# A change to a kernel

A Trainium2 kernel in Tile. Each change is traced through the code before it is run; then its result is given, and at the end why.

## The inputs

From the reference program:

~~~python
D_MODEL = 1024
BATCH = 1
SEQ = 512
DEPTH = 2
N_A = DEPTH // 2
N_B = DEPTH - N_A
H_A = 4
DK_A = D_MODEL // H_A
DV_A = 2 * DK_A
WIDTH_A = H_A * DV_A
CHUNK = 128
ROPE_BASE_A = 10000.0
H_B = 16
QK_NOPE = 128
QK_ROPE = 64
V_HEAD = 128
Q_LORA = 768
KV_LORA = 512
WIDTH_B = H_B * V_HEAD
Q_BLOCK = 128
ROPE_BASE_B = 10000.0
IN_A = H_A * DK_A * 2 + WIDTH_A + WIDTH_A
IN_B = Q_LORA + WIDTH_B
DEEPNORM_ALPHA = (2.0 * DEPTH) ** 0.25
DEEPNORM_BETA = (8.0 * DEPTH) ** -0.25
kernel_name = "yoco_retention_mla_gated_deepnorm"
_drawn_inputs = setup_inputs
def setup_inputs(seed: int = 0) -> dict:
    key = jax.random.key(seed)
    ks = jax.random.split(key, 16)
    nrm = jax.random.normal
    f32 = jnp.float32
    return {
        "x": nrm(ks[0], (BATCH, SEQ, D_MODEL), f32),
        "a_w_in": nrm(ks[1], (N_A, D_MODEL, IN_A), f32) * D_MODEL ** -0.5,
        "a_w_out": nrm(ks[2], (N_A, WIDTH_A, D_MODEL), f32) * (WIDTH_A ** -0.5 * DEEPNORM_BETA),
        "b_w_in": nrm(ks[3], (N_B, D_MODEL, IN_B), f32) * D_MODEL ** -0.5,
        "b_q_norm": 1.0 + 0.02 * nrm(ks[4], (N_B, Q_LORA), f32),
        "b_w_uq": nrm(ks[5], (N_B, Q_LORA, H_B * (QK_NOPE + QK_ROPE)), f32) * Q_LORA ** -0.5,
        "b_w_out": nrm(ks[6], (N_B, WIDTH_B, D_MODEL), f32) * (WIDTH_B ** -0.5 * DEEPNORM_BETA),
        "kv_w_down": nrm(ks[7], (D_MODEL, KV_LORA + QK_ROPE), f32) * D_MODEL ** -0.5,
        "kv_norm": 1.0 + 0.02 * nrm(ks[8], (KV_LORA,), f32),
        "kv_w_up": nrm(ks[9], (KV_LORA, H_B * (QK_NOPE + V_HEAD)), f32) * KV_LORA ** -0.5,
        "ln_g": 1.0 + 0.02 * nrm(ks[10], (DEPTH, D_MODEL), f32),
        "ln_b": 0.02 * nrm(ks[11], (DEPTH, D_MODEL), f32),
    }
def setup_inputs(seed=0):
    import zlib
    import numpy as np
    out = dict(_drawn_inputs(seed))
    spreads = {}
    factors = {'b_q_norm': 8.0, 'kv_norm': 8.0}
    for name, (base, spread) in spreads.items():
        noise = np.random.default_rng([zlib.crc32(name.encode()), seed]).standard_normal(out[name].shape)
        drawn = base * np.exp(spread * noise) if base else spread * noise
        out[name] = __import__('jax').numpy.asarray(drawn.astype(out[name].dtype))
    for name, factor in factors.items():
        out[name] = (out[name] * factor).astype(out[name].dtype)
    return out
~~~

## The kernel

This version passes the check below. Parts that the changes do not touch are left out, as marked.

~~~python
from contextlib import ExitStack
import concourse.bass as bass
import concourse.tile as tile
from concourse import mybir
from concourse.masks import make_identity
from concourse._compat import with_exitstack
F32 = mybir.dt.float32
BF16 = mybir.dt.bfloat16
F32R = mybir.dt.float32r
AF = mybir.ActivationFunctionType
ALU = mybir.AluOpType
P = 128
S = 512
D = 1024
NT = S // P
KX = D // P
H_A, DK_A, DV_A = 4, 256, 512
H_B, NOPE, ROPE, VH = 16, 128, 64, 128
QL, KVL = 768, 512
WARM = 9
NP = H_B // 2
ALPHA = (2.0 * 2) ** 0.25
SCALE_B = (NOPE + ROPE) ** -0.5
WC = 1024
EAGER = 7
LN_EPS, RMS_EPS = 1e-5, 1e-6
SC_AT = {3: (0, 0), 2: (1, 0), 0: (1, 384), 1: (2, 0)}
class Weights:
    def __init__(self, nc, stage, parts, ahead):
        self.nc, self.stage, self.parts, self.ahead = nc, stage, parts, ahead
        self.todo, self.ready, self.n, self.place = [], [], 0, {}
    def issue(self, between=None):
        nc = self.nc
        name, aps, n = self.todo.pop(0)
        st = self.stage.tile([P, WC], F32, tag="wst", name="wst")
        pool, th, tl = self.place[name].pop(0) if self.place.get(name) else (self.parts, "whi", "wlo")
        hi = pool.tile([P, WC], F32R, tag=th, name="whi")
        lo = pool.tile([P, WC], F32R, tag=tl, name="wlo")
        for j, ap in enumerate(aps if isinstance(aps, list) else [aps]):
            sl = slice(j * n, (j + 1) * n)
            if j and between:
                between()
            nc.sync.dma_start(st[:, sl], ap)
            nc.scalar.copy(hi[:, sl], st[:, sl])
            eng = nc.gpsimd if self.n % 3 == 2 and self.n > EAGER else nc.vector
            eng.tensor_tensor(out=lo[:, sl], in0=st[:, sl], in1=hi.bitcast(F32)[:, sl], op=ALU.subtract)
        self.n += 1
        self.ready.append((name, hi, lo))
    def get(self, name):
        while self.todo and len(self.ready) < 1 + self.ahead:
            self.issue()
        got, hi, lo = self.ready.pop(0)
        assert got == name, (got, name)
        return hi, lo
@with_exitstack
def trunk_kernel(ctx, tc, a):
    nc = tc.nc
    out = a["out"]
    const = ctx.enter_context(tc.tile_pool(name="const", bufs=1))
    keep = ctx.enter_context(tc.tile_pool(name="keep", bufs=1))
    wst = ctx.enter_context(tc.tile_pool(name="wst", bufs=2))
    wpt = ctx.enter_context(tc.tile_pool(name="wpt", bufs=4))
    psum = ctx.enter_context(tc.tile_pool(name="psum", bufs=8, space=bass.MemoryType.PSUM))
    def bank():
        return psum.tile([P, 512], F32, tag="ps", name="ps")
    def mm3(ps, l, r, start, stop):
        (lh, ll), (rh, rl) = l, r
        nc.tensor.matmul(ps, lhsT=lh, rhs=rh, start=start, stop=False)
        nc.tensor.matmul(ps, lhsT=lh, rhs=rl, start=False, stop=False)
        nc.tensor.matmul(ps, lhsT=ll, rhs=rh, start=False, stop=stop)
    def split(hi, lo, src):
        nc.scalar.copy(hi, src)
        nc.vector.tensor_tensor(out=lo, in0=src, in1=hi.bitcast(F32), op=ALU.subtract)
    W = Weights(nc, wst, wpt, 2)
    def w_a(key, tag, h):
        return [(f"{tag}{h}", a[key][4 * h + t], 1024) for t in range(4)]
    order = [("qk0", [a["w_qk0"][2 * c], a["w_qk0"][2 * c + 1]], 512) for c in range(KX // 2)]
    for h in range(H_A):
        order += w_a("w_v", "v", h) + w_a("w_g", "g", h)
        if h:
            order += w_a("w_ao", "o", h - 1)
        if h + 1 < H_A:
            order += [(f"qk{h + 1}", a["w_qk"][4 * h + t], 1024) for t in range(4)]
    order += w_a("w_ao", "o", H_A - 1)
    order += [("lat", a["w_lat"][t], 1024) for t in range(4)]
    order += [("ql0", a["w_ql0"][t], 1024) for t in range(4)]
    order += [("ql1", a["w_ql1"][t, :, 0:n], n) for t, n in ((0, 960), (1, 960), (2, 640))]
    def w_r(g):
        return [(f"r{g}", a["w_r"][2 * g + t], 768) for t in range(2)]
    def w_q(i):
        return [(f"q{i}", a["w_q"][i], 768)]
    def w_k(i):
        return [(f"k{i}", a["w_k"][i], 512)]
    def w_gb(i):
        return [(f"gb{i}", a["w_gb"][i], 1024)]
    def w_vb(p):
        return [(f"vb{p}", a["w_vb"][p], 1024)]
    def w_bo(p, half):
        return [(f"bo{p}.{half}", a["w_bo"][2 * p + half], 1024)]
    order += w_gb(0) + w_k(0) + w_r(0) + w_q(0) + w_vb(0)
# ... lines 101 to 118 left out
    W.todo = order
    r = keep.tile([P, NT, D], F32, tag="r", name="r")
    xTs = r.rearrange("p a b -> p (a b)")
    xTh = keep.tile([P, KX, S], F32R, tag="xTh", name="xTh")
    xTl = keep.tile([P, KX, S], F32R, tag="xTl", name="xTl")
    def load_xT(k):
        sl = slice(k * S, (k + 1) * S)
        nc.sync.dma_start(xTs[:, sl], a["xT"][:, sl])
        hi, lo = (t.rearrange("p a b -> p (a b)")[:, sl] for t in (xTh, xTl))
        if k == 0:
            nc.vector.tensor_copy(hi, xTs[:, sl])
            nc.vector.tensor_tensor(out=lo, in0=xTs[:, sl], in1=hi.bitcast(F32), op=ALU.subtract)
        else:
            split(hi, lo, xTs[:, sl])
    ident = const.tile([P, P], F32, tag="ident", name="ident")
    make_identity(nc, ident)
    g1 = keep.tile([P, D], F32, tag="lng", name="g1")
    b1 = keep.tile([P, D], F32, tag="lnb", name="b1")
    qg = keep.tile([P, QL], F32, tag="qg", name="qg")
    mhalf = const.tile([P, 1], F32, tag="mhalf", name="mhalf")
    nc.gpsimd.memset(mhalf, -0.5)
    warm = const.tile([P, 1], F32, tag="warm", name="warm")
    nc.scalar.copy(warm, mhalf)
    zero = keep.tile([P, 512], BF16, tag="kvg", name="zero")
    nc.vector.memset(zero, 0.0)
    ps_w = bank()
    for _ in range(WARM):
        nc.tensor.matmul(ps_w, lhsT=zero[:, :P], rhs=zero, start=True, stop=True)
    kvg = keep.tile([P, KVL], F32, tag="kvg", name="kvg")
    keep.tile([P, 96], F32, tag="fill", name="fill")
    for k in range(0, KX, 2):
        load_xT(k)
        W.issue(between=lambda: load_xT(k + 1))
    def xT(k, n=None):
        if n is None:
            return xTh[:, k, :], xTl[:, k, :]
        sl = slice(n * P, (n + 1) * P)
        return xTh[:, k, sl], xTl[:, k, sl]
    def rsqrt(pool, dst, src, mul, eps):
        t = pool.tile([P, 1], F32, tag="rs_t", name="rs_t", bufs=4)
        nc.vector.tensor_scalar(t, src, float(mul), float(eps), op0=ALU.mult, op1=ALU.add)
        nc.gpsimd.tensor_tensor(out=dst, in0=t, in1=mhalf, op=ALU.pow)
    def ln_stats(pool, n):
        st = pool.tile([P, 2, 6], F32, tag="ln_st", name="ln_st", bufs=4)
        for hf in range(2):
            nc.vector.bn_stats(st[:, hf, :], r[:, n, hf * 512 : (hf + 1) * 512])
        mv = pool.tile([P, 2], F32, tag="ln_mv", name="ln_mv", bufs=4)
        nc.vector.bn_aggr(mv, st.rearrange("p a b -> p (a b)"))
        rs = pool.tile([P, 1], F32, tag="ln_rs", name="ln_rs", bufs=4)
        rsqrt(pool, rs, mv[:, 1:2], 1.0, LN_EPS)
        return mv, rs
    def ln_apply(pool, n, g, b, stats, on_vector):
        mv, rs = stats
        halves = [slice(hf * 512, (hf + 1) * 512) for hf in range(2)]
        for sl in halves[:on_vector]:
            y = r[:, n, sl]
            nc.vector.scalar_tensor_tensor(out=y, in0=y, scalar=mv[:, 0:1], in1=g[:, sl], op0=ALU.subtract, op1=ALU.mult)
        for sl in halves[:on_vector]:
            y = r[:, n, sl]
            nc.vector.scalar_tensor_tensor(out=y, in0=y, scalar=rs, in1=b[:, sl], op0=ALU.mult, op1=ALU.add)
        if on_vector < 2:
            nm = pool.tile([P, 1], F32, tag="ln_nm", name="ln_nm", bufs=4)
            nc.vector.scalar_tensor_tensor(out=nm, in0=mv[:, 0:1], scalar=-1.0, in1=rs, op0=ALU.mult, op1=ALU.mult)
        for sl in halves[on_vector:]:
            y = r[:, n, sl]
            nc.scalar.activation(y, y, AF.Identity, scale=rs, bias=nm)
            nc.gpsimd.tensor_tensor(out=y, in0=y, in1=g[:, sl], op=ALU.mult)
            nc.gpsimd.tensor_tensor(out=y, in0=y, in1=b[:, sl], op=ALU.add)
    def x1T(k, n=None):
        sl = slice(0, S) if n is None else slice(n * P, (n + 1) * P)
        return x1h[:, k, sl], x1l[:, k, sl]
    def transposed(src, hi, lo, n, k0, nk):
        ps = bank()
        for k in range(nk):
            nc.tensor.transpose(out=ps[:, k * P : (k + 1) * P], in_=src[:, k * P : (k + 1) * P], identity=ident)
        sl = slice(n * P, (n + 1) * P)
        split(
            hi[:, k0 : k0 + nk, sl],
            lo[:, k0 : k0 + nk, sl],
            ps[:, : nk * P].rearrange("p (a b) -> p a b", b=P),
        )
    uv, qr, qn_, kn_, vb, pr, pT, ogb = {}, {}, {}, {}, {}, {}, {}, {}
    def x1_transposes(n):
        for c in range(2):
            transposed(r[:, n, c * 512 : (c + 1) * 512], x1h, x1l, n, 4 * c, 4)
    with tc.tile_pool(name="pa", bufs=1) as pa:
        cosA = pa.tile([P, S], F32, tag="cosA", name="cosA")
        sinA = pa.tile([P, S], F32, tag="sinA", name="sinA")
        decay = pa.tile([P, H_A, S], F32, tag="decay", name="decay")
        nc.sync.dma_start(cosA, a["cosA"])
        nc.sync.dma_start(sinA, a["sinA"])
        qk, vv, sT, gs, og, oT = {}, {}, {}, {}, {}, {}
        def proj_qk(h):
            first = {}
            if h == 0:
                for nm in ("q", "k"):
                    first[nm] = [bank(), bank()]
                for k in range(KX):
                    if k % 2 == 0:
                        wh, wl = W.get("qk0")
                    xh, xl = xT(k)
                    parts = ((wh, xh), (wh, xl), (wl, xh))
                    sls = [slice((k % 2) * 512 + i * P, (k % 2) * 512 + (i + 1) * P) for i in range(4)]
                    banks = first["q"] + first["k"]
                    steps = [(i, j) for j in range(3) for i in range(4)] if k == 0 else [(i, j) for i in range(4) for j in range(3)]
                    for i, j in steps:
                        l, x_ = parts[j]
                        nc.tensor.matmul(banks[i], lhsT=l[:, sls[i]], rhs=x_, start=k == j == 0, stop=k == KX - 1 and j == 2)
            for nm in ("q", "k"):
                ps = first.get(nm, [])
                for t in range(0 if ps else 2):
                    wh, wl = W.get(f"qk{h}")
                    p_ = bank()
                    ps.append(p_)
                    for k in range(KX):
                        sl = slice(k * P, (k + 1) * P)
                        mm3(p_, (wh[:, sl], wl[:, sl]), xT(k), k == 0, k == KX - 1)
                rr = pa.tile([P, 2, S], F32, tag="rope", name="rope", bufs=2)
                ta = pa.tile([P, S], F32, tag="ropeA", name="ropeA")
                tb = pa.tile([P, S], F32, tag="ropeB", name="ropeB")
                nc.vector.tensor_tensor(out=ta, in0=ps[0], in1=cosA, op=ALU.mult)
                nc.vector.tensor_tensor(out=tb, in0=ps[1], in1=sinA, op=ALU.mult)
                eng = nc.vector
                eng.tensor_tensor(out=rr[:, 0, :], in0=ta, in1=tb, op=ALU.subtract)
                tc_ = pa.tile([P, S], F32, tag="ropeA", name="ropeA")
                td = pa.tile([P, S], F32, tag="ropeB", name="ropeB")
                nc.vector.tensor_tensor(out=tc_, in0=ps[1], in1=cosA, op=ALU.mult)
                nc.vector.tensor_tensor(out=td, in0=ps[0], in1=sinA, op=ALU.mult)
                eng.tensor_tensor(out=rr[:, 1, :], in0=tc_, in1=td, op=ALU.add)
                hi = pa.tile([P, 2, S], F32R, tag=nm + "h", name=nm + "h")
                lo = pa.tile([P, 2, S], F32R, tag=nm + "l", name=nm + "l")
                split(hi, lo, rr)
                qk[nm] = (hi, lo)
        def token_proj(name):
            ps = [bank() for _ in range(NT)]
            for c in range(4):
                wh, wl = W.get(name)
                for n in range(NT):
                    for j in range(2):
                        k = 2 * c + j
                        sl = slice(j * 512, (j + 1) * 512)
                        mm3(ps[n], xT(k, n), (wh[:, sl], wl[:, sl]), k == 0, k == KX - 1)
            return ps
        def proj_v(h):
            ps = token_proj(f"v{h}")
            hi = pa.tile([P, NT, DV_A], F32R, tag="vh", name="vh")
            lo = pa.tile([P, NT, DV_A], F32R, tag="vl", name="vl")
            for n in range(NT):
                split(hi[:, n, :], lo[:, n, :], ps[n])
            vv[h] = (hi, lo)
        def scores(h):
            hi = pa.tile([P, 1280], F32R, tag="sTh", name="sTh")
            lo = pa.tile([P, 1280], F32R, tag="sTl", name="sTl")
            at, off = [], 0
            (qh, ql), (kh, kl) = qk["q"], qk["k"]
            for mb in range(NT):
                n = S - mb * P
                ps = bank()
                for dc in range(2):
                    ks = slice(mb * P, (mb + 1) * P)
                    qs = slice(mb * P, S)
                    mm3(ps[:, :n], (kh[:, dc, ks], kl[:, dc, ks]), (qh[:, dc, qs], ql[:, dc, qs]), dc == 0, dc == 1)
                sf = pa.tile([P, S], F32, tag="sf", name="sf", bufs=2)
                nc.vector.tensor_tensor(out=sf[:, :n], in0=ps[:, :n], in1=decay[:, h, :n], op=ALU.mult)
                split(hi[:, off : off + n], lo[:, off : off + n], sf[:, :n])
                at.append(off)
                off += n
            sT[h] = (hi, lo, at)
        def gate(h):
            ps = token_proj(f"g{h}")
            g = pa.tile([P, NT, DV_A], F32, tag="gs", name="gs")
            for n in range(NT):
                th = pa.tile([P, DV_A], F32, tag="th", name="th")
                nc.scalar.activation(th, ps[n], AF.Tanh, scale=0.5)
                nc.vector.scalar_tensor_tensor(out=g[:, n, :], in0=th, scalar=1.0, in1=ps[n], op0=ALU.add, op1=ALU.mult)
            gs[h] = g
        def inner(h):
            sh, sl_, at = sT[h]
            vh, vl = vv[h]
            o = pa.tile([P, NT, DV_A], F32, tag="og", name="og")
            for n in range(NT):
                ps = bank()
                for mb in range(n + 1):
                    c = slice(at[mb] + (n - mb) * P, at[mb] + (n - mb + 1) * P)
                    mm3(ps, (sh[:, c], sl_[:, c]), (vh[:, mb, :], vl[:, mb, :]), mb == 0, mb == n)
                st = pa.tile([P, 6], F32, tag="o_st", name="o_st", bufs=2)
                mv = pa.tile([P, 2], F32, tag="o_mv", name="o_mv", bufs=2)
                rs = pa.tile([P, 1], F32, tag="o_rs", name="o_rs", bufs=2)
                nc.vector.bn_stats(st, ps)
                nc.vector.bn_aggr(mv, st)
                rsqrt(pa, rs, mv[:, 1:2], 4.0, 4.0 * LN_EPS)
                nc.vector.scalar_tensor_tensor(
                    out=o[:, n, :], in0=ps, scalar=mv[:, 0:1], in1=gs[h][:, n, :], op0=ALU.subtract, op1=ALU.mult
                )
                nc.scalar.activation(o[:, n, :], o[:, n, :], AF.Copy, scale=rs)
            og[h] = o
        def transposes(h):
            if h == 0:
                pa.tile([P, 48], F32, tag="fill", name="fill")
            hi = pa.tile([P, NT, 4, P], F32R, tag="oTh", name="oTh")
            lo = pa.tile([P, NT, 4, P], F32R, tag="oTl", name="oTl")
            for n in range(NT):
                ps = bank()
                for k in range(4):
                    nc.tensor.transpose(out=ps[:, k * P : (k + 1) * P], in_=og[h][:, n, k * P : (k + 1) * P], identity=ident)
                split(
                    hi[:, n, :, :].rearrange("p a b -> p (a b)"),
                    lo[:, n, :, :].rearrange("p a b -> p (a b)"),
                    ps,
                )
            oT[h] = (hi, lo)
        def out_proj(h, half, n, w):
            hi, lo = oT[h]
            ps = bank()
            for k in range(4):
                wh, wl = w[k // 2]
                sl = slice((k % 2) * 512, (k % 2 + 1) * 512)
                mm3(ps, (hi[:, n, k, :], lo[:, n, k, :]), (wh[:, sl], wl[:, sl]), k == 0, k == 3)
            dst = r[:, n, half * 512 : (half + 1) * 512]
            if h == 0:
                nc.vector.scalar_tensor_tensor(out=dst, in0=dst, scalar=ALPHA, in1=ps, op0=ALU.mult, op1=ALU.add)
            else:
                nc.vector.tensor_tensor(out=dst, in0=dst, in1=ps, op=ALU.add)
        W.place["o3"] = [(pa, t + "h", t + "l") for t in ("q", "k", "v", "sT")]
        proj_qk(0)
        for h in range(H_A):
            proj_v(h)
            if h == 0:
                for j in range(H_A):
                    nc.sync.dma_start(decay[:, j, :], a["decay"][:, j, :])
            if h == 1:
                nc.sync.dma_start(g1, a["ln_g"][0:1, :].broadcast_to([P, D]))
                nc.sync.dma_start(b1, a["ln_b"][0:1, :].broadcast_to([P, D]))
                nc.sync.dma_start(kvg, a["kv_norm"].broadcast_to([P, KVL]))
                nc.sync.dma_start(qg, a["q_norm"].broadcast_to([P, QL]))
            scores(h)
            gate(h)
# ... lines 356 to 358 left out
            inner(h)
            if h:
                for half in range(2):
                    w = [W.get(f"o{h - 1}") for _ in range(2)]
                    for n in range(NT):
                        out_proj(h - 1, half, n, w)
# ... lines 365 to 367 left out
        x1h = keep.tile([P, KX, S], F32R, tag="xTh", name="x1h")
        x1l = keep.tile([P, KX, S], F32R, tag="xTl", name="x1l")
# ... lines 370 to 376 left out
    pb = ctx.enter_context(tc.tile_pool(name="pb", bufs=1))
    lat_h = pb.tile([P, 4, S], F32R, tag="lat_h", name="lat_h")
    lat_l = pb.tile([P, 4, S], F32R, tag="lat_l", name="lat_l")
    qlt_h = pb.tile([P, 6, S], F32R, tag="qlt_h", name="qlt_h")
    qlt_l = pb.tile([P, 6, S], F32R, tag="qlt_l", name="qlt_l")
    krp = pb.tile([P, S], F32R, tag="krp", name="krp")
    cosR = pb.tile([P, S], F32, tag="cosR", name="cosR")
    sinR = pb.tile([P, S], F32, tag="sinR", name="sinR")
    mask = pb.tile([P, P], F32, tag="mask", name="mask")
    def rope_proj(g):
        ps = []
        for _ in range(2):
# ... lines 389 to 394 left out
        t = pb.tile([P, 2, 2, S], F32R, tag="uv", name="uv")
        def turned(j, by):
            y = pb.tile([P, S], F32, tag="tmp", name="turn", bufs=3)
            nc.vector.tensor_tensor(out=y, in0=ps[j], in1=by, op=ALU.mult)
            return y
        c0, s0 = turned(0, cosR), turned(0, sinR)
        s1 = turned(1, sinR)
# ... lines 402 to 407 left out
    def rope_stack(i):
        t = pb.tile([P, 2, S], F32R, tag="qr", name="qr", bufs=2)
        rows = slice((i % 4) * 32, (i % 4) * 32 + 32)
        for j in range(2):
            for rep in range(2):
                at = rep * ROPE + j * 32
                nc.scalar.dma_start(t.bitcast(F32)[at : at + 32, :, :], uv[i // 4].bitcast(F32)[rows, j, :, :])
        qr[i] = (t[:, 0, :], t[:, 1, :])
    def head_proj(i, which="qk"):
        for dst, nm, nk, (sh, sl_) in ((qn_, "q", 6, (qlt_h, qlt_l)), (kn_, "k", 4, (lat_h, lat_l))):
# ... lines 418 to 424 left out
            pool, th, tl = (keep, "kvg", "qg") if nm == "q" else (pb, "knh", "knl")
            hi = pool.tile([P, S], F32R, tag=th, name=nm + "nh")
            lo = pool.tile([P, S], F32R, tag=tl, name=nm + "nl")
            split(hi, lo, ps)
            dst[i] = (hi, lo)
    def values(p):
        wh, wl = W.get(f"vb{p}")
        hi = pb.tile([P, NT, 2 * VH], F32R, tag="vbh", name="vbh", bufs=1)
        lo = pb.tile([P, NT, 2 * VH], F32R, tag="vbl", name="vbl", bufs=1)
        for n2 in range(2):
            ps = bank()
            for j in range(2):
                n = 2 * n2 + j
                ts = slice(n * P, (n + 1) * P)
                for k in range(4):
                    sl = slice(k * 256, (k + 1) * 256)
                    mm3(ps[:, j * 256 : (j + 1) * 256], (lat_h[:, k, ts], lat_l[:, k, ts]), (wh[:, sl], wl[:, sl]), k == 0, k == 3)
            split(
                hi[:, 2 * n2 : 2 * n2 + 2, :].rearrange("p a b -> p (a b)"),
                lo[:, 2 * n2 : 2 * n2 + 2, :].rearrange("p a b -> p (a b)"),
                ps,
            )
        vb[p] = (hi, lo)
    with tc.tile_pool(name="pb1", bufs=1) as p1:
        cosB = p1.tile([P, NT, ROPE], F32, tag="cosB", name="cosB")
        sinB = p1.tile([P, NT, ROPE], F32, tag="sinB", name="sinB")
        ss = p1.tile([P, NT, 4], F32, tag="ss", name="ss")
        rs = p1.tile([P, NT, 2], F32, tag="rs", name="rs")
        latn, qn = {}, {}
        def lat(n):
            ps = bank()
            for k in range(KX):
                wh, wl = wlat[k // 2]
                sl = slice((k % 2) * 512, (k % 2 + 1) * 512)
                mm3(ps, x1T(k, n), (wh[:, sl], wl[:, sl]), k == 0, k == KX - 1)
            jk = pb.tile([P, 512], F32, tag="tmp", name="junk", bufs=3)
            nc.scalar.activation(jk, ps, AF.Square, accum_out=ss[:, n, 0:1])
            rsqrt(p1, rs[:, n, 0:1], ss[:, n, 0:1], 1.0 / KVL, RMS_EPS)
            y = pb.tile([P, KVL], F32, tag="vbl" if n % 2 else "vbh", name="latn")
            nc.vector.scalar_tensor_tensor(out=y, in0=ps, scalar=rs[:, n, 0:1], in1=kvg, op0=ALU.mult, op1=ALU.mult)
            latn[n] = y
        wlat = [W.get("lat") for _ in range(4)]
        lat(0)
        for t, nm in ((cosB, "cosB"), (sinB, "sinB"), (mask, "mask"), (cosR, "cosR"), (sinR, "sinR")):
# ... lines 469 to 486 left out
        for n in range(NT):
            y = p1.tile([P, QL], F32, tag="qn", name="qn", bufs=4)
            nc.scalar.copy(y[:, 0:512], ps0[n])
            jk = pb.tile([P, 512], F32, tag="tmp", name="junk", bufs=3)
            nc.scalar.activation(jk, ps0[n], AF.Square, accum_out=ss[:, n, 1:2])
            qn[n] = y
        ps1 = [bank() for _ in range(NT)]
        for c, ks in enumerate(((0, 1, 2), (3, 4, 5), (6, 7))):
# ... lines 495 to 499 left out
        krt = p1.tile([P, NT, 2, ROPE], F32, tag="krt", name="krt")
        for n in range(NT):
            jk = pb.tile([P, 512], F32, tag="tmp", name="junk", bufs=3)
# ... lines 503 to 510 left out
        ta = p1.tile([P, NT, ROPE], F32, tag="rbA", name="rbA")
        tb = p1.tile([P, NT, ROPE], F32, tag="rbB", name="rbB")
        raw = krt[:, :, 1, :]
        nc.gpsimd.tensor_tensor(out=ta, in0=raw, in1=cosB, op=ALU.mult)
        nc.gpsimd.tensor_tensor(out=tb[:, :, 0:32], in0=raw[:, :, 32:64], in1=sinB[:, :, 0:32], op=ALU.mult)
# ... lines 516 to 519 left out
        def gate_b(i):
            wh, wl = W.get(f"gb{i}")
            ps = bank()
            for k in range(KX):
                sl = slice(k * P, (k + 1) * P)
                mm3(ps, (wh[:, sl], wl[:, sl]), x1T(k), k == 0, k == KX - 1)
            th = pb.tile([P, S], F32, tag="tmp", name="thb", bufs=3)
            nc.scalar.activation(th, ps, AF.Tanh, scale=0.5)
            g = pb.tile([P, S], F32, tag="gsb", name="gsb", bufs=3)
            nc.vector.scalar_tensor_tensor(out=g, in0=th, scalar=1.0, in1=ps, op0=ALU.add, op1=ALU.mult)
            gsb[i] = g
        def q_transposes(n):
            transposed(qn[n], qlt_h, qlt_l, n, 0, 4)
            transposed(qn[n][:, 512:768], qlt_h, qlt_l, n, 4, 2)
# ... lines 534 to 542 left out
        kh2 = pb.tile([P, S], F32R, tag="tmp", name="kh2", bufs=3)
# ... lines 544 to 551 left out
    p2 = ctx.enter_context(tc.tile_pool(name="pb2", bufs=1))
    p2.tile([P, 96], F32, tag="fill", name="fill")
    def scores_b(i):
        banks = [bank() for _ in range(3)]
        (qh, ql), (kh, kl), (rh, rl) = qn_[i], kn_[i], qr[i]
        p_ = p2.tile([P, 1280], F32, tag="p", name="p", bufs=1)
        sm = p2.tile([P, NT, 4], F32, tag="sm", name="sm", bufs=2)
# ... lines 559 to 576 left out
    def p_transposes(i):
        hi = p2.tile([P, 3, 512], F32R, tag="pTh", name="pTh", bufs=1)
        lo = p2.tile([P, 3, 512], F32R, tag="pTl", name="pTl", bufs=1)
# ... lines 580 to 590 left out
    def attend(i):
        p, hh = divmod(i, 2)
        if hh == 0 and p == NP - 1:
            t = pb.tile([P, 2, 2, S], F32R, tag="uv", name="og_last")
            ogb[p] = (t[:, 0, :, :], t[:, 1, :, :])
        elif hh == 0:
            ogb[p] = (
                keep.tile([P, 2, S], F32R, tag="lng", name="ogh"),
                keep.tile([P, 2, S], F32R, tag="lnb", name="ogl"),
            )
        hi, lo = ogb[p]
        (vh, vl), (th, tl) = vb[p], pT[i]
        ps = bank()
# ... lines 604 to 614 left out
        t = pb.tile([P, S], F32, tag="tmp", name="ogt", bufs=3)
        nc.vector.scalar_tensor_tensor(out=t, in0=ps, scalar=0.5, in1=gsb[i], op0=ALU.mult, op1=ALU.mult)
        split(hi[:, hh, :], lo[:, hh, :], t)
    def out_tile(n, half, pairs, at=0, cols=512, begun=None, only=None):
        ps = bank()[:, :cols] if begun is None else begun
        ts = slice(n * P, (n + 1) * P)
        for j, (p, (wh, wl)) in enumerate(pairs):
# ... lines 622 to 633 left out
        else:
            nc.vector.tensor_tensor(out=dst, in0=dst, in1=ps, op=ALU.add)
    def out_b(p, half):
        w = W.get(f"bo{p}.{half}")
        for n in range(NT):
            out_tile(n, half, [(p, w)])
# ... lines 640 to 677 left out
    g2 = p2.tile([P, D], F32, tag="pTh", name="g2")
    b2 = p2.tile([P, D], F32, tag="pTl", name="b2")
    nc.scalar.dma_start(g2, a["ln_g"][1:2, :].broadcast_to([P, D]))
    nc.scalar.dma_start(b2, a["ln_b"][1:2, :].broadcast_to([P, D]))
    for half in range(2):
        w[half].append((NP - 1, W.get(f"bo{NP - 1}.{half}")))
    stats = {}
    def finish(n):
        ln_apply(p2, n, g2, b2, stats[n], 1)
        for half in range(2):
            sl = slice(half * 512, (half + 1) * 512)
            nc.sync.dma_start(out[n * P : (n + 1) * P, sl], r[:, n, sl])
# ... lines 690 to 697 left out
    st = p2.tile([P, 4, 6], F32, tag="ln_st4", name="ln_st4")
    mv = p2.tile([P, 2], F32, tag="ln_mv", name="ln_mv", bufs=4)
    rs = p2.tile([P, 1], F32, tag="ln_rs", name="ln_rs", bufs=4)
# ... lines 701 to 709 left out
    for sl in (slice(0, 512), slice(512, 1024)):
        y = r[:, last, sl]
        nc.vector.scalar_tensor_tensor(out=y, in0=y, scalar=mv[:, 0:1], in1=g2[:, sl], op0=ALU.subtract, op1=ALU.mult)
    for sl, queue in ((slice(0, 512), nc.sync), (quarters[2], nc.scalar), (quarters[3], nc.sync)):
# ... lines 714 to 716 left out
def _tiles(w, rows, cols):
    import numpy as np
    k, n = w.shape
    t = w.reshape(k // rows, rows // P, P, n // cols, cols).transpose(3, 0, 2, 1, 4)
    return np.ascontiguousarray(t).reshape(n // cols, k // rows, P, rows // P * cols)
def _constants():
    import numpy as np
    def angles(half):
        inv = (10000.0 ** (-np.arange(half) / half)).astype(np.float32)
        return (np.arange(S, dtype=np.float32)[:, None] * inv[None, :]).astype(np.float64)
# ... lines 727 to 733 left out
    c["cosR"] = np.tile(np.cos(ang), (4, 1)).astype(f)
    c["sinR"] = np.tile(np.sin(ang), (4, 1)).astype(f)
    lg = np.log1p(-np.exp2(-5.0 - np.arange(H_A)))
    diff = np.arange(S)[None, :] - np.arange(P)[:, None]
    dec = np.where(diff >= 0, np.exp(np.maximum(diff, 0)[None] * lg[:, None, None]), 0.0) * DK_A**-0.5
# ... lines 739 to 742 left out
def kernel(**inputs):
# ... lines 744 to 749 left out
    qk, wv = H_A * DK_A, H_A * DV_A
# ... lines 751 to 753 left out
    def flat(t):
        return t.reshape(-1, t.shape[-2], t.shape[-1])
# ... lines 756 to 759 left out
    for c, (lo, hi) in enumerate(((0, 3), (3, 6), (6, 8))):
# ... lines 761 to 768 left out
        "w_v": flat(_tiles(wi[:, 2 * qk : 2 * qk + wv], 256, 512)),
        "w_g": flat(_tiles(wi[:, 2 * qk + wv :], 256, 512)),
# ... lines 771 to 792 left out
    for name, arr in arrays.items():
        feed[f"in_{name}"] = arr
        args[name] = nc.dram_tensor(f"in_{name}", arr.shape, mybir.dt.from_np(arr.dtype), kind="ExternalInput").ap()
    args["out"] = nc.dram_tensor("out_y", (S, D), F32, kind="ExternalOutput").ap()
# ... lines 797 to 801 left out
~~~

## The check

Each version is built for the chip and then run in the instruction-level simulator with its race detector on. The run must end, and the outputs must be finite and agree with the reference within bounds. A version can fail by a data race, a semaphore race, a deadlock, NaN or inf, wrong values, a read of memory that it has not written, or a refusal by the build. The simulator fills memory that was never written with NaN and refuses most reads of bytes that still belong to an earlier tile. Tile gives a tile its slot at its first write; tiles of one tag take their slots in the order in which the code first writes them, while other ready work may be reordered; a deadlock over slots is found when the kernel is built.

## Change 1, to the kernel above

~~~diff
--- before.py
+++ after.py
@@ -29,10 +29,14 @@
     def __init__(self, nc, stage, parts, ahead):
         self.nc, self.stage, self.parts, self.ahead = nc, stage, parts, ahead
         self.todo, self.ready, self.n, self.place = [], [], 0, {}
+    def load(self, ap):
+        st = self.stage.tile([P, WC], F32, tag="wst", name="wst")
+        self.nc.sync.dma_start(st, ap)
+        return st
     def issue(self, between=None):
         nc = self.nc
         name, aps, n = self.todo.pop(0)
-        st = self.stage.tile([P, WC], F32, tag="wst", name="wst")
+        st = aps() if callable(aps) else self.stage.tile([P, WC], F32, tag="wst", name="wst")
         pool, th, tl = self.place[name].pop(0) if self.place.get(name) else (self.parts, "whi", "wlo")
         hi = pool.tile([P, WC], F32R, tag=th, name="whi")
         lo = pool.tile([P, WC], F32R, tag=tl, name="wlo")
@@ -40,7 +44,8 @@
             sl = slice(j * n, (j + 1) * n)
             if j and between:
                 between()
-            nc.sync.dma_start(st[:, sl], ap)
+            if not callable(ap):
+                nc.sync.dma_start(st[:, sl], ap)
             nc.scalar.copy(hi[:, sl], st[:, sl])
             eng = nc.gpsimd if self.n % 3 == 2 and self.n > EAGER else nc.vector
             eng.tensor_tensor(out=lo[:, sl], in0=st[:, sl], in1=hi.bitcast(F32)[:, sl], op=ALU.subtract)
@@ -58,8 +63,9 @@
     out = a["out"]
     const = ctx.enter_context(tc.tile_pool(name="const", bufs=1))
     keep = ctx.enter_context(tc.tile_pool(name="keep", bufs=1))
-    wst = ctx.enter_context(tc.tile_pool(name="wst", bufs=2))
     wpt = ctx.enter_context(tc.tile_pool(name="wpt", bufs=4))
+    layer_a = ctx.enter_context(ExitStack())
+    wst = layer_a.enter_context(tc.tile_pool(name="wstA", bufs=8))
     psum = ctx.enter_context(tc.tile_pool(name="psum", bufs=8, space=bass.MemoryType.PSUM))
     def bank():
         return psum.tile([P, 512], F32, tag="ps", name="ps")
@@ -74,14 +80,41 @@
     W = Weights(nc, wst, wpt, 2)
     def w_a(key, tag, h):
         return [(f"{tag}{h}", a[key][4 * h + t], 1024) for t in range(4)]
+    def w_vg(h):
+        v, g, s = a["w_v"], a["w_g"], {}
+        def sub(out, x, y, eng):
+            eng.tensor_tensor(out=out, in0=x, in1=y, op=ALU.subtract)
+            return out
+        def p1(t):
+            s["v0", t] = W.load(v[4 * h + t])
+            return s["v0", t]
+        def p6(t):
+            s["g0", t] = W.load(g[4 * h + t])
+            s["g1", t] = W.load(g[4 * h + 2 + t])
+            sub(s["v0", t], s["g0", t], s["v0", t], nc.vector)
+            return sub(s["g1", t], s["g1", t], s["v0", t], nc.vector)
+        def p2(t):
+            s["v1", t] = W.load(v[4 * h + 2 + t])
+            return s["v1", t]
+        def p5(t):
+            sub(s["v1", t], s["v1", t], s["g1", t], nc.gpsimd)
+            return s["v0", t]
+        def p7(t):
+            s["g1", t] = W.load(g[4 * h + 2 + t])
+            return sub(s["g0", t], s["g1", t], s["g0", t], nc.gpsimd)
+        def p4(t):
+            return s["v1", t]
+        def p3(t):
+            return s["g1", t]
+        def entry(f, t):
+            return (f"{f.__name__}.{h}", lambda: f(t), 1024)
+        return [entry(f, t) for f in (p1, p6, p2, p5, p7, p4, p3) for t in range(2)]
     order = [("qk0", [a["w_qk0"][2 * c], a["w_qk0"][2 * c + 1]], 512) for c in range(KX // 2)]
     for h in range(H_A):
-        order += w_a("w_v", "v", h) + w_a("w_g", "g", h)
-        if h:
-            order += w_a("w_ao", "o", h - 1)
+        order += w_vg(h)
         if h + 1 < H_A:
             order += [(f"qk{h + 1}", a["w_qk"][4 * h + t], 1024) for t in range(4)]
-    order += w_a("w_ao", "o", H_A - 1)
+        order += w_a("w_ao", "o", h)
     order += [("lat", a["w_lat"][t], 1024) for t in range(4)]
     order += [("ql0", a["w_ql0"][t], 1024) for t in range(4)]
     order += [("ql1", a["w_ql1"][t, :, 0:n], n) for t, n in ((0, 960), (1, 960), (2, 640))]
@@ -132,19 +165,17 @@
             split(hi, lo, xTs[:, sl])
     ident = const.tile([P, P], F32, tag="ident", name="ident")
     make_identity(nc, ident)
-    g1 = keep.tile([P, D], F32, tag="lng", name="g1")
-    b1 = keep.tile([P, D], F32, tag="lnb", name="b1")
-    qg = keep.tile([P, QL], F32, tag="qg", name="qg")
+    s1h = keep.tile([P, 4, 256], F32R, tag="lng", name="s1h")
+    s1l = keep.tile([P, 4, 256], F32R, tag="lnb", name="s1l")
     mhalf = const.tile([P, 1], F32, tag="mhalf", name="mhalf")
     nc.gpsimd.memset(mhalf, -0.5)
     warm = const.tile([P, 1], F32, tag="warm", name="warm")
     nc.scalar.copy(warm, mhalf)
-    zero = keep.tile([P, 512], BF16, tag="kvg", name="zero")
+    zero = wst.tile([P, 512], BF16, tag="wst", name="zero")
     nc.vector.memset(zero, 0.0)
     ps_w = bank()
     for _ in range(WARM):
         nc.tensor.matmul(ps_w, lhsT=zero[:, :P], rhs=zero, start=True, stop=True)
-    kvg = keep.tile([P, KVL], F32, tag="kvg", name="kvg")
     keep.tile([P, 96], F32, tag="fill", name="fill")
     for k in range(0, KX, 2):
         load_xT(k)
@@ -201,31 +232,59 @@
     def x1_transposes(n):
         for c in range(2):
             transposed(r[:, n, c * 512 : (c + 1) * 512], x1h, x1l, n, 4 * c, 4)
-    with tc.tile_pool(name="pa", bufs=1) as pa:
+    pa = layer_a.enter_context(tc.tile_pool(name="pa", bufs=1))
+    if True:
         cosA = pa.tile([P, S], F32, tag="cosA", name="cosA")
         sinA = pa.tile([P, S], F32, tag="sinA", name="sinA")
-        decay = pa.tile([P, H_A, S], F32, tag="decay", name="decay")
         nc.sync.dma_start(cosA, a["cosA"])
         nc.sync.dma_start(sinA, a["sinA"])
-        qk, vv, sT, gs, og, oT = {}, {}, {}, {}, {}, {}
+        xv = xTs.rearrange("p (a b) -> p a b", b=S)
+        forms = {"s1": (s1h, s1l)}
+        for nm in ("s2", "s3", "s4"):
+            forms[nm] = tuple(pa.tile([P, 4, 256], F32R, tag=nm + e, name=nm + e) for e in "hl")
+        def block(k0, n0):
+            return lambda k, n: xT(k0 + k, n0 + n)
+        def form(nm):
+            def at(k, n):
+                hi, lo = forms[nm]
+                ts = slice(n * P, (n + 1) * P)
+                return hi[:, k, ts], lo[:, k, ts]
+            return at
+        def x_forms():
+            a11, a12 = xv[:, 0:4, 0:256], xv[:, 4:8, 0:256]
+            a21, a22 = xv[:, 0:4, 256:512], xv[:, 4:8, 256:512]
+            f1, f2, f3 = (wst.tile([P, 4, 256], F32, tag="wst", name="xsum") for _ in range(3))
+            nc.gpsimd.tensor_tensor(out=f1, in0=a21, in1=a22, op=ALU.add)
+            nc.gpsimd.tensor_tensor(out=f2, in0=f1, in1=a11, op=ALU.subtract)
+            split(*forms["s2"], f2)
+            nc.gpsimd.tensor_tensor(out=f3, in0=a11, in1=a21, op=ALU.subtract)
+            split(*forms["s3"], f3)
+            split(*forms["s1"], f1)
+            nc.gpsimd.tensor_tensor(out=f2, in0=a12, in1=f2, op=ALU.subtract)
+            split(*forms["s4"], f2)
+        qk, vv, sT, gs, oT, dec = {}, {}, {}, {}, {}, {}
+        def tmp(name):
+            return pa.tile([P, S], F32, tag="tmpA", name=name, bufs=3)
         def proj_qk(h):
-            first = {}
+            banks = {}
             if h == 0:
                 for nm in ("q", "k"):
-                    first[nm] = [bank(), bank()]
+                    banks[nm] = [bank(), bank()]
                 for k in range(KX):
                     if k % 2 == 0:
                         wh, wl = W.get("qk0")
                     xh, xl = xT(k)
                     parts = ((wh, xh), (wh, xl), (wl, xh))
                     sls = [slice((k % 2) * 512 + i * P, (k % 2) * 512 + (i + 1) * P) for i in range(4)]
-                    banks = first["q"] + first["k"]
+                    four = banks["q"] + banks["k"]
                     steps = [(i, j) for j in range(3) for i in range(4)] if k == 0 else [(i, j) for i in range(4) for j in range(3)]
                     for i, j in steps:
                         l, x_ = parts[j]
-                        nc.tensor.matmul(banks[i], lhsT=l[:, sls[i]], rhs=x_, start=k == j == 0, stop=k == KX - 1 and j == 2)
-            for nm in ("q", "k"):
-                ps = first.get(nm, [])
+                        nc.tensor.matmul(four[i], lhsT=l[:, sls[i]], rhs=x_, start=k == j == 0, stop=k == KX - 1 and j == 2)
+            hi = pa.tile([P, 4, S], F32R, tag="bh", name="qkh")
+            lo = pa.tile([P, 4, S], F32R, tag="bl", name="qkl")
+            for w, nm in enumerate(("q", "k")):
+                ps = banks.get(nm, [])
                 for t in range(0 if ps else 2):
                     wh, wl = W.get(f"qk{h}")
                     p_ = bank()
@@ -233,69 +292,93 @@
                     for k in range(KX):
                         sl = slice(k * P, (k + 1) * P)
                         mm3(p_, (wh[:, sl], wl[:, sl]), xT(k), k == 0, k == KX - 1)
-                rr = pa.tile([P, 2, S], F32, tag="rope", name="rope", bufs=2)
-                ta = pa.tile([P, S], F32, tag="ropeA", name="ropeA")
-                tb = pa.tile([P, S], F32, tag="ropeB", name="ropeB")
+                rr = pa.tile([P, 1280], F32, tag=("sTh", "sTl")[w], name="rope")
+                ta, tb = tmp("ropeA"), tmp("ropeB")
                 nc.vector.tensor_tensor(out=ta, in0=ps[0], in1=cosA, op=ALU.mult)
                 nc.vector.tensor_tensor(out=tb, in0=ps[1], in1=sinA, op=ALU.mult)
-                eng = nc.vector
-                eng.tensor_tensor(out=rr[:, 0, :], in0=ta, in1=tb, op=ALU.subtract)
-                tc_ = pa.tile([P, S], F32, tag="ropeA", name="ropeA")
-                td = pa.tile([P, S], F32, tag="ropeB", name="ropeB")
+                nc.vector.tensor_tensor(out=rr[:, 0:S], in0=ta, in1=tb, op=ALU.subtract)
+                tc_, td = tmp("ropeA"), tmp("ropeB")
                 nc.vector.tensor_tensor(out=tc_, in0=ps[1], in1=cosA, op=ALU.mult)
                 nc.vector.tensor_tensor(out=td, in0=ps[0], in1=sinA, op=ALU.mult)
-                eng.tensor_tensor(out=rr[:, 1, :], in0=tc_, in1=td, op=ALU.add)
-                hi = pa.tile([P, 2, S], F32R, tag=nm + "h", name=nm + "h")
-                lo = pa.tile([P, 2, S], F32R, tag=nm + "l", name=nm + "l")
-                split(hi, lo, rr)
-                qk[nm] = (hi, lo)
-        def token_proj(name):
-            ps = [bank() for _ in range(NT)]
-            for c in range(4):
-                wh, wl = W.get(name)
-                for n in range(NT):
-                    for j in range(2):
-                        k = 2 * c + j
-                        sl = slice(j * 512, (j + 1) * 512)
-                        mm3(ps[n], xT(k, n), (wh[:, sl], wl[:, sl]), k == 0, k == KX - 1)
-            return ps
-        def proj_v(h):
-            ps = token_proj(f"v{h}")
-            hi = pa.tile([P, NT, DV_A], F32R, tag="vh", name="vh")
-            lo = pa.tile([P, NT, DV_A], F32R, tag="vl", name="vl")
-            for n in range(NT):
-                split(hi[:, n, :], lo[:, n, :], ps[n])
-            vv[h] = (hi, lo)
+                nc.vector.tensor_tensor(out=rr[:, S : 2 * S], in0=tc_, in1=td, op=ALU.add)
+                split(
+                    hi[:, 2 * w : 2 * w + 2, :].rearrange("p a b -> p (a b)"),
+                    lo[:, 2 * w : 2 * w + 2, :].rearrange("p a b -> p (a b)"),
+                    rr[:, 0 : 2 * S],
+                )
+            qk[h] = (hi, lo)
         def scores(h):
             hi = pa.tile([P, 1280], F32R, tag="sTh", name="sTh")
             lo = pa.tile([P, 1280], F32R, tag="sTl", name="sTl")
             at, off = [], 0
-            (qh, ql), (kh, kl) = qk["q"], qk["k"]
+            qh, ql = qk[h]
             for mb in range(NT):
                 n = S - mb * P
                 ps = bank()
                 for dc in range(2):
                     ks = slice(mb * P, (mb + 1) * P)
                     qs = slice(mb * P, S)
-                    mm3(ps[:, :n], (kh[:, dc, ks], kl[:, dc, ks]), (qh[:, dc, qs], ql[:, dc, qs]), dc == 0, dc == 1)
-                sf = pa.tile([P, S], F32, tag="sf", name="sf", bufs=2)
-                nc.vector.tensor_tensor(out=sf[:, :n], in0=ps[:, :n], in1=decay[:, h, :n], op=ALU.mult)
+                    mm3(ps[:, :n], (qh[:, 2 + dc, ks], ql[:, 2 + dc, ks]), (qh[:, dc, qs], ql[:, dc, qs]), dc == 0, dc == 1)
+                sf = tmp("sf")
+                nc.vector.tensor_tensor(out=sf[:, :n], in0=ps[:, :n], in1=dec[h][:, :n], op=ALU.mult)
                 split(hi[:, off : off + n], lo[:, off : off + n], sf[:, :n])
                 at.append(off)
                 off += n
             sT[h] = (hi, lo, at)
-        def gate(h):
-            ps = token_proj(f"g{h}")
+        def product(name, x_):
+            ps = [bank(), bank()]
+            for t in range(2):
+                wh, wl = W.get(name)
+                for n in range(2):
+                    for j in range(2):
+                        k = 2 * t + j
+                        sl = slice(j * 512, (j + 1) * 512)
+                        mm3(ps[n], x_(k, n), (wh[:, sl], wl[:, sl]), k == 0, k == 3)
+            return ps
+        def values_and_gates(h):
+            m = pa.tile([P, 2, 2, S], F32, tag="oTh", name="m")
+            c = pa.tile([P, 4, S], F32, tag="oTl", name="c")
             g = pa.tile([P, NT, DV_A], F32, tag="gs", name="gs")
-            for n in range(NT):
-                th = pa.tile([P, DV_A], F32, tag="th", name="th")
-                nc.scalar.activation(th, ps[n], AF.Tanh, scale=0.5)
-                nc.vector.scalar_tensor_tensor(out=g[:, n, :], in0=th, scalar=1.0, in1=ps[n], op0=ALU.add, op1=ALU.mult)
             gs[h] = g
+            dec[h] = c[:, 3, :]
+            nc.sync.dma_start(dec[h], a["decay"][:, h, :])
+            def plus(out, x_, ps):
+                nc.vector.tensor_tensor(out=out, in0=x_, in1=ps, op=ALU.add)
+                return out
+            def gated(n, x_):
+                th = tmp("th")
+                nc.scalar.activation(th, x_, AF.Tanh, scale=0.5)
+                nc.vector.scalar_tensor_tensor(out=g[:, n, :], in0=th, scalar=1.0, in1=x_, op0=ALU.add, op1=ALU.mult)
+            ps1 = product(f"p1.{h}", block(0, 0))
+            for n in range(2):
+                nc.scalar.copy(m[:, 0, n, :], ps1[n])
+            ps6 = product(f"p6.{h}", form("s2"))
+            for n in range(2):
+                plus(m[:, 1, n, :], m[:, 0, n, :], ps6[n])
+            scores(h)
+            ps2 = product(f"p2.{h}", block(4, 0))
+            hi = pa.tile([P, NT, DV_A], F32R, tag="bh", name="vh")
+            lo = pa.tile([P, NT, DV_A], F32R, tag="bl", name="vl")
+            vv[h] = (hi, lo)
+            for n in range(2):
+                split(hi[:, n, :], lo[:, n, :], plus(tmp("v"), m[:, 0, n, :], ps2[n]))
+            ps5 = product(f"p5.{h}", form("s1"))
+            for n in range(2):
+                plus(c[:, n, :], m[:, 1, n, :], ps5[n])
+            ps7 = product(f"p7.{h}", form("s3"))
+            for n in range(2):
+                plus(m[:, 0, n, :], m[:, 1, n, :], ps7[n])
+                gated(2 + n, plus(c[:, 2 + n, :], m[:, 0, n, :], ps5[n]))
+            ps4 = product(f"p4.{h}", block(4, 2))
+            for n in range(2):
+                split(hi[:, 2 + n, :], lo[:, 2 + n, :], plus(tmp("v"), m[:, 0, n, :], ps4[n]))
+            ps3 = product(f"p3.{h}", form("s4"))
+            for n in range(2):
+                gated(n, plus(c[:, n, :], c[:, n, :], ps3[n]))
         def inner(h):
             sh, sl_, at = sT[h]
             vh, vl = vv[h]
-            o = pa.tile([P, NT, DV_A], F32, tag="og", name="og")
+            o = gs[h]
             for n in range(NT):
                 ps = bank()
                 for mb in range(n + 1):
@@ -308,19 +391,16 @@
                 nc.vector.bn_aggr(mv, st)
                 rsqrt(pa, rs, mv[:, 1:2], 4.0, 4.0 * LN_EPS)
                 nc.vector.scalar_tensor_tensor(
-                    out=o[:, n, :], in0=ps, scalar=mv[:, 0:1], in1=gs[h][:, n, :], op0=ALU.subtract, op1=ALU.mult
+                    out=o[:, n, :], in0=ps, scalar=mv[:, 0:1], in1=o[:, n, :], op0=ALU.subtract, op1=ALU.mult
                 )
                 nc.scalar.activation(o[:, n, :], o[:, n, :], AF.Copy, scale=rs)
-            og[h] = o
         def transposes(h):
-            if h == 0:
-                pa.tile([P, 48], F32, tag="fill", name="fill")
             hi = pa.tile([P, NT, 4, P], F32R, tag="oTh", name="oTh")
             lo = pa.tile([P, NT, 4, P], F32R, tag="oTl", name="oTl")
             for n in range(NT):
                 ps = bank()
                 for k in range(4):
-                    nc.tensor.transpose(out=ps[:, k * P : (k + 1) * P], in_=og[h][:, n, k * P : (k + 1) * P], identity=ident)
+                    nc.tensor.transpose(out=ps[:, k * P : (k + 1) * P], in_=gs[h][:, n, k * P : (k + 1) * P], identity=ident)
                 split(
                     hi[:, n, :, :].rearrange("p a b -> p (a b)"),
                     lo[:, n, :, :].rearrange("p a b -> p (a b)"),
@@ -339,32 +419,27 @@
                 nc.vector.scalar_tensor_tensor(out=dst, in0=dst, scalar=ALPHA, in1=ps, op0=ALU.mult, op1=ALU.add)
             else:
                 nc.vector.tensor_tensor(out=dst, in0=dst, in1=ps, op=ALU.add)
-        W.place["o3"] = [(pa, t + "h", t + "l") for t in ("q", "k", "v", "sT")]
+        W.place["o3"] = [(pa, t + "h", t + "l") for t in ("s2", "s3", "s4", "sT")]
         proj_qk(0)
+        x_forms()
         for h in range(H_A):
-            proj_v(h)
-            if h == 0:
-                for j in range(H_A):
-                    nc.sync.dma_start(decay[:, j, :], a["decay"][:, j, :])
-            if h == 1:
-                nc.sync.dma_start(g1, a["ln_g"][0:1, :].broadcast_to([P, D]))
-                nc.sync.dma_start(b1, a["ln_b"][0:1, :].broadcast_to([P, D]))
-                nc.sync.dma_start(kvg, a["kv_norm"].broadcast_to([P, KVL]))
-                nc.sync.dma_start(qg, a["q_norm"].broadcast_to([P, QL]))
-            scores(h)
-            gate(h)
+            values_and_gates(h)
             if h == 0:
                 for n in range(NT):
                     nc.sync.dma_start(r[:, n, :], a["x"][:, n, :])
             inner(h)
-            if h:
-                for half in range(2):
-                    w = [W.get(f"o{h - 1}") for _ in range(2)]
-                    for n in range(NT):
-                        out_proj(h - 1, half, n, w)
             if h + 1 < H_A:
                 proj_qk(h + 1)
             transposes(h)
+            if h + 1 < H_A:
+                for half in range(2):
+                    w = [W.get(f"o{h}") for _ in range(2)]
+                    for n in range(NT):
+                        out_proj(h, half, n, w)
+        g1 = keep.tile([P, D], F32, tag="lng", name="g1")
+        b1 = keep.tile([P, D], F32, tag="lnb", name="b1")
+        nc.sync.dma_start(g1, a["ln_g"][0:1, :].broadcast_to([P, D]))
+        nc.sync.dma_start(b1, a["ln_b"][0:1, :].broadcast_to([P, D]))
         x1h = keep.tile([P, KX, S], F32R, tag="xTh", name="x1h")
         x1l = keep.tile([P, KX, S], F32R, tag="xTl", name="x1l")
         w = [W.get("o3") for _ in range(4)]
@@ -374,7 +449,13 @@
             ln_apply(keep, n, g1, b1, ln_stats(keep, n), 2)
             if n >= 2:
                 x1_transposes(n - 2)
+    layer_a.close()
+    W.stage = ctx.enter_context(tc.tile_pool(name="wstB", bufs=2))
     pb = ctx.enter_context(tc.tile_pool(name="pb", bufs=1))
+    kvg = pb.tile([P, KVL], F32, tag="kvg", name="kvg")
+    qg = pb.tile([P, QL], F32, tag="qg", name="qg")
+    nc.sync.dma_start(kvg, a["kv_norm"].broadcast_to([P, KVL]))
+    nc.sync.dma_start(qg, a["q_norm"].broadcast_to([P, QL]))
     lat_h = pb.tile([P, 4, S], F32R, tag="lat_h", name="lat_h")
     lat_l = pb.tile([P, 4, S], F32R, tag="lat_l", name="lat_l")
     qlt_h = pb.tile([P, 6, S], F32R, tag="qlt_h", name="qlt_h")
@@ -422,9 +503,9 @@
             for k in range(nk):
                 sl = slice(k * P, (k + 1) * P)
                 mm3(ps, (wh[:, sl], wl[:, sl]), (sh[:, k, :], sl_[:, k, :]), k == 0, k == nk - 1)
-            pool, th, tl = (keep, "kvg", "qg") if nm == "q" else (pb, "knh", "knl")
-            hi = pool.tile([P, S], F32R, tag=th, name=nm + "nh")
-            lo = pool.tile([P, S], F32R, tag=tl, name=nm + "nl")
+            th, tl = ("kvg", "qg") if nm == "q" else ("knh", "knl")
+            hi = pb.tile([P, S], F32R, tag=th, name=nm + "nh")
+            lo = pb.tile([P, S], F32R, tag=tl, name=nm + "nl")
             split(hi, lo, ps)
             dst[i] = (hi, lo)
     def values(p):
@@ -511,8 +592,10 @@
         ta = p1.tile([P, NT, ROPE], F32, tag="rbA", name="rbA")
         tb = p1.tile([P, NT, ROPE], F32, tag="rbB", name="rbB")
         raw = krt[:, :, 1, :]
-        nc.gpsimd.tensor_tensor(out=ta, in0=raw, in1=cosB, op=ALU.mult)
-        nc.gpsimd.tensor_tensor(out=tb[:, :, 0:32], in0=raw[:, :, 32:64], in1=sinB[:, :, 0:32], op=ALU.mult)
+        tc.keep_in_program_order(nc.gpsimd.tensor_tensor(out=ta, in0=raw, in1=cosB, op=ALU.mult))
+        tc.keep_in_program_order(
+            nc.gpsimd.tensor_tensor(out=tb[:, :, 0:32], in0=raw[:, :, 32:64], in1=sinB[:, :, 0:32], op=ALU.mult)
+        )
         nc.gpsimd.tensor_tensor(out=tb[:, :, 32:64], in0=raw[:, :, 0:32], in1=sinB[:, :, 32:64], op=ALU.mult)
         for rep in range(2):
             nc.gpsimd.tensor_tensor(out=krt[:, :, rep, :], in0=ta, in1=tb, op=ALU.add)
~~~

### Trace

1. The diff, in order.
   - `Weights.load` and callable entries: tag "wst", sync DMA.
   - Pools: `wstA` (8 slots) and `pa` go under `layer_a`; later `wstB` (2).
   - `w_vg`: seven products in place of v and g loads; the `o` loads move.
   - `lng`/`lnb` first hold `s1h`/`s1l`; `zero` goes to tag "wst"; `kvg`/`qg` move to `pb`.
   - `x_forms`: s1 to s4, three "wst" tiles.
   - `proj_qk`: tags bh/bl, rope in sTh/sTl, `tmpA` (3).
   - `values_and_gates`: m, c in oTh/oTl, `gs`, decay in `c[:, 3, :]`.
   - `inner`/`transposes` work in `gs`; `out_proj(h)` runs in its own trip; o3 places become s2, s3, s4, sT.
   - `layer_a.close()`; two `keep_in_program_order` calls.

2. Is the algebra right? X blocks: a11, a12 (tokens 0:256, k 0:4 and 4:8), a21, a22. B11 = v0, B21 = v1, B12 = g0, B22 = g1; tile `4h+t` holds contraction rows 256t on, so t = 0, 1 are the upper half. `x_forms` gives S1 = a21+a22, S2 = S1−a11, S3 = a11−a21, S4 = a12−S2. `p6` makes v0 := g0−v0 = T1 and g1 := g1−T1 = T2. `p5` makes v1 := v1−T2 and returns T1. `p7` reloads g1 and makes g0 := g1−g0 = T3. `p4` uses v1 = B21−T2, `p3` uses B22. These are Winograd's seven products, with P4's sign reversed.

3. Recombination. `m0`=P1, `m1`=P1+P6=U2. v rows 0,1 = P1+P2. `c[0:2]`=U2+P5. `m0`:=U2+P7; `c[2:4]`=m0+P5 is the lower gate. The lower v is m0+P4', where the reversed sign calls for the plus that is written. The upper gate is `c`+P3. Overwriting m0 in the P7 loop comes after m0's last use as P1, in `split(... ps2[n])`. All four quadrants come out right, and `block(4, 2)` is a22.

4. Does the in-place rewriting reach a tile before its split? `p1` returns v0, and `issue` splits it into hi/lo; only `p6` later overwrites it. T2 is split in p6's issue before `p5` reads it, and T1 is split when p5 returns. The overwrite of v0 is a write after read and the reads of T2 and T1 come after their writes, all on tracked tiles, which Tile orders.

5. Slots of "wst" in program order. After p1: 2 live. p6 adds g0, g1 for each t: 6. p2 adds two: 8 of 8. p5 loads nothing, and its subtraction ends g1, its split ends v0. p7 then needs two and four have been freed. p4, p3 load none. So the peak is exactly 8, and each freed holder's last access is written before the next first write.

6. Could the x sums push that over 8? `get("qk0")` is called four times from 4 ready entries: calls three and four issue p1(0) and p1(1). So v0×2 + f1, f2, f3 = 5 at `x_forms`. p6 is issued only in the first `product`, after the last split of f2. Tiles of the tag keep that order, so p6(1) waits at most for sums that depend on x alone. No cycle.

7. Names and order of `W.get`. Calls: p1, p6, p2, p5, p7, p4, p3 twice each, qk(h+1) four times, o(h) four times. `order` appends the same, and for h=3 no qk and then o3, lat. `entry(f, t)` binds f and t as parameters, so no late binding. For list entries `callable(aps)` is false, and the per-part DMA still runs.

8. o3 places. `get("p3.3")` issues o3_0 and o3_1, into s2 (last read in p6.3) and s3 (p7.3). o3_2 comes at the first `get("o3")`, after p3.3 has read s4; o3_3 goes to sT after `inner(3)`. Size 1024 fp32 fits 4×256 and 1280.

9. Shared tags in pa. bh: qk written by `proj_qk`, last read by `scores(h)`; vh is first written after p2, later in the code. sTh: rope, then scores, then inner, then the next rope. oTh: m ends at the lower v, `transposes` comes later, and `out_proj(h)` precedes the next m. `c[:, 3, :]` holds decay until `scores(h)`, and is overwritten only in the p7 loop. `gs`: `inner` reads and writes the same slice `o[:, n, :]`, each n before the transposes. Nothing is read unwritten: rr's `0 : 2 * S` is filled by the two halves. These orders hold.

10. `tmpA` with 3 slots: ta, tb, tc_ fill it; td waits for ta or tb, freed by the subtraction written before. PSUM: `ps5` is kept over p7, 4 banks in all, of 8. Each `ps[n]` has its own bank, started once at k=0, stopped at k=3.

11. Operands. `plus` has one PSUM input, `gated` none; the Trainium skill's PSUM page allows VectorE one. GpSimd works on SBUF only in `x_forms`, p5 and p7. `scores` takes k from rows `2 + dc`, as stored for w=1.

12. `x_forms` reads `xTs`, which is r; the x loads into r come after head 0's products, and Tile orders that write after the reads. g1/b1 are loaded into lng/lnb after p5.3's last read of s1.

13. Space in layer A, in bytes. const 576; keep 3·16384+8192+384+640 = 58368; wpt 32768; wstA 32768. pa: cos/sin 4096, s2–s4 24576, bh/bl 16384, sT 10240, tmpA 6144, oT 16384, gs 8192, small 320 = 86336. Sum 210816, under about 208 KiB, the figure in the Trainium skill's SBUF page. The old version sums to 212032, so this shrinks. In layer B `kvg`+`qg` merely move from keep to pb and wstB equals the old wst.

14. Closing the pools. `layer_a` leaves pa first, then wstA, the reverse of SBUF opening; psum lies in another memory. lat_0 and lat_1 are issued before the close, but their hi/lo are in wpt and their staging work is already written. Later issues use `W.stage` = wstB. `kvg` and `qg` are loaded in pb before `lat(0)` reads kvg.

15. `tc.keep_in_program_order` takes an instruction; its definition is not shown. The earlier GpSimd work it would stand behind (weight remainders, the `rsqrt` pow, for the second call the `ta` product) needs nothing that these two instructions write and no slot whose last reader stands behind them, so that ordering makes no cycle. The left-out parts of `kernel`, `attend`, `head_proj` and `scores_b` are not judged.

16. Weighing: no fault stands. The riskiest access is p2's load as the eighth live "wst" tile, with p7's reload behind it; `sub(s["v1", t], s["v1", t], s["g1", t], nc.gpsimd)`, the last use of g1 before that reload, closes it. Remaining doubt lies with the builder call and with rounding growth in the seven-product form, which three-term fp32r products should keep small. The forecast is a pass.

Verdict before the run: it passes the check (chance of passing: 81 in 100).

### Result

The version passed the check. It also gave the right result on a Trainium2 chip.

## Why change 1 passed

A near version deadlocked:

~~~text
DeadlockException: Deadlock detected!
Tile xsum_314 (needed by I-317, InstTensorTensor from kernel.py::258) is waiting for a slot of tag 'wst' of pool 'wstA' (bufs=2); all of that tag's slots are held by wst_226, wst_256.
Tile decay_466 (needed by I-467, InstDMACopy from kernel.py::269) is waiting for a slot of tag 'decay' (without tag= or offset=, a tile's tag is its name) of pool 'pa' (bufs=1); all of that tag's slots are held by decay_172.
If the tiles on a line above must be live at the same time, raise bufs= for their tag or give some of them another tag.
  line 887, in kernel: with tile.TileContext(nc) as tc:
~~~

From that version to this one (the hunks that bear on the fault; 6 others are left out):

~~~diff
--- before.py
+++ after.py
@@ -66,5 +66,5 @@
     wpt = ctx.enter_context(tc.tile_pool(name="wpt", bufs=4))
     layer_a = ctx.enter_context(ExitStack())
-    wst = layer_a.enter_context(tc.tile_pool(name="wstA", bufs=2))
+    wst = layer_a.enter_context(tc.tile_pool(name="wstA", bufs=8))
     psum = ctx.enter_context(tc.tile_pool(name="psum", bufs=8, space=bass.MemoryType.PSUM))
     def bank():
@@ -93,20 +93,21 @@
             s["g1", t] = W.load(g[4 * h + 2 + t])
             sub(s["v0", t], s["g0", t], s["v0", t], nc.vector)
-            s["t2", t] = wst.tile([P, WC], F32, tag="wst", name="wsum")
-            return sub(s["t2", t], s["g1", t], s["v0", t], nc.vector)
+            return sub(s["g1", t], s["g1", t], s["v0", t], nc.vector)
         def p2(t):
             s["v1", t] = W.load(v[4 * h + 2 + t])
             return s["v1", t]
+        def p5(t):
+            sub(s["v1", t], s["v1", t], s["g1", t], nc.gpsimd)
+            return s["v0", t]
         def p7(t):
+            s["g1", t] = W.load(g[4 * h + 2 + t])
             return sub(s["g0", t], s["g1", t], s["g0", t], nc.gpsimd)
-        def p5(t):
-            return s["v0", t]
         def p4(t):
-            return sub(s["v1", t], s["v1", t], s["t2", t], nc.gpsimd)
+            return s["v1", t]
         def p3(t):
             return s["g1", t]
         def entry(f, t):
             return (f"{f.__name__}.{h}", lambda: f(t), 1024)
-        return [entry(f, t) for f in (p1, p6, p2, p7, p5, p4, p3) for t in range(2)]
+        return [entry(f, t) for f in (p1, p6, p2, p5, p7, p4, p3) for t in range(2)]
     order = [("qk0", [a["w_qk0"][2 * c], a["w_qk0"][2 * c + 1]], 512) for c in range(KX // 2)]
     for h in range(H_A):
@@ -265,9 +264,6 @@
             split(*forms["s4"], f2)
         qk, vv, sT, gs, oT, dec = {}, {}, {}, {}, {}, {}
-        def load_decay(h):
-            dec[h] = pa.tile([P, S], F32, tag="decay", name="decay")
-            nc.sync.dma_start(dec[h], a["decay"][:, h, :])
         def tmp(name):
-            return pa.tile([P, S], F32, tag="tmpA", name=name, bufs=4)
+            return pa.tile([P, S], F32, tag="tmpA", name=name, bufs=3)
         def proj_qk(h):
             banks = {}
@@ -330,7 +326,6 @@
                 off += n
             sT[h] = (hi, lo, at)
-            if h + 1 < H_A:
-                load_decay(h + 1)
-        def product(ps, name, x_, first):
+        def product(name, x_):
+            ps = [bank(), bank()]
             for t in range(2):
                 wh, wl = W.get(name)
~~~

It holds because every staging tile finds a slot. The rule, from the setup and the message: tiles of one tag are first written in code order, and one waits while all its tag's slots are held.

Before `x_forms`, the third and fourth `get("qk0")` issue `p1` for t = 0 and 1, so both `v0` tiles stay live until `p6` and `p5`. With f1, f2, f3 that is 5 live. The near version had `bufs=2`: `xsum_314` waits for 'wst', held by `wst_226` and `wst_256` (likely those two). Their release needs `p6` loads, which come after the sums in the same tag. The `decay_466` line is likely a consequence: `load_decay(h + 1)` needs the slot of `decay_172`, whose reader `scores(0)` presumably stands behind the blocked products, as it does here (its place in the near version is not printed).

`bufs=8` alone would not do. The near `w_vg` keeps v0, g0, g1, t2 and v1 for both t: 10 live by the end of `p2` (not run). This version writes T2 into g1, giving 2 + 4 + 2 = 8. `sub(s["v1", t], s["v1", t], s["g1", t], nc.gpsimd)` then ends g1, and `p5`, now before `p7`, ends v0; so `p7`'s two reloads find freed slots.

The trace in hindsight. The forecast was right. Steps 5 and 6 decided it: they count 8 of 8 staging slots, then 5 live at `x_forms`, and the near version's message shows the same tag stuck at two slots. The recounts agree: 210816 bytes for the printed layer A tiles against 212032 before, four banks while `ps5` is kept over `p7`, and the issue of `o3` entries two ahead.

Step 15 rested on a guess about `tc.keep_in_program_order`, whose definition is not printed; the result settles that the build accepts it without a deadlock. It also settles the doubt about rounding in the seven-product form, in the simulator and in the chip run reported. Step 13 could count only printed tiles.

To carry over. When prefetched weight tiles are kept for later in-place sums and temporaries share their tag, list the live tiles at each first write in code order, lookahead included, and check that whatever frees a full tag's slot does not need a later tile of that tag.
